# A change to a kernel

A Trainium2 kernel in raw Bass. Each change is traced through the code before it is run; then its result is given, and at the end why.

## The inputs

From the reference program:

~~~python
D_MODEL = 1024
BATCH = 1
SEQ = 512
DEPTH = 1
GRID_W = 64
CTX_LEN = 256
D_MIX = D_MODEL
RET_HEADS = 4
RET_WIDTH = D_MIX // 2
RET_DK = RET_WIDTH // RET_HEADS
RET_DV = RET_WIDTH // RET_HEADS
GLA_HEADS = 4
GLA_WIDTH = D_MIX - RET_WIDTH
GLA_DV = GLA_WIDTH // GLA_HEADS
GLA_DK = GLA_DV // 2
GLA_RANK = 16
GLA_GATE_NORM = 16.0
CHUNK = 64
ROPE_BASE = 10000.0
N_KEYS = 128
N_EXPERTS = N_KEYS * N_KEYS
PEER_HEADS = 8
PEER_TOPK = 16
PEER_DQ = 256
PEER_BLOCK = 128
N_MOD = 6
EPS = 1e-6
IN_SIZES = (RET_WIDTH, RET_WIDTH, RET_WIDTH, RET_WIDTH,
            GLA_HEADS * GLA_DK, GLA_HEADS * GLA_DK, GLA_WIDTH, GLA_WIDTH,
            GLA_RANK, GLA_RANK)
IN_COLS = sum(IN_SIZES)
F32 = jnp.float32
PLE_DIM = 256
D_MIX_2 = D_MODEL
CONV_WIDTH = D_MIX_2 // 2
CONV_HEADS = 8
POOL_WIDTH = D_MIX_2 - CONV_WIDTH
POOL_WINDOWS = (2, 4, 8, 16)
POOL_GROUP = POOL_WIDTH // len(POOL_WINDOWS)
IN_PROJ_WIDTH = 3 * CONV_WIDTH + POOL_WIDTH
CONV_K = 3
PEER_QDIM = 256
def setup_inputs(seed=0):
    out = dict(first_inputs(seed))
    for name, value in second_inputs(seed + 1).items():
        if name != "x":
            out[name + "_2"] = value
    return out
def setup_inputs(seed=0):
    import zlib
    import numpy as np
    out = dict(_drawn_inputs(seed))
    spreads = {}
    factors = {'norm1_w': 2.829,
     'gla_gk_bias_f': 3.721,
     'gla_gk_bias_b': 3.542,
     'g_ple_2': 7.811,
     'norm2_w': 2.708}
    for name, (base, spread) in spreads.items():
        noise = np.random.default_rng([zlib.crc32(name.encode()), seed]).standard_normal(out[name].shape)
        drawn = base * np.exp(spread * noise) if base else spread * noise
        out[name] = __import__('jax').numpy.asarray(drawn.astype(out[name].dtype))
    for name, factor in factors.items():
        out[name] = (out[name] * factor).astype(out[name].dtype)
    return out
~~~

## The kernel

This version passes the check below. Parts that the changes do not touch are left out, as marked.

~~~python
import numpy as np
from contextlib import ExitStack
import concourse.bass as bass
from concourse import mybir
P = 128
F32 = mybir.dt.float32
U32 = mybir.dt.uint32
ALU = mybir.AluOpType
ACT = mybir.ActivationFunctionType
AX_X = mybir.AxisListType.X
D = 1024
KT = D // P
# ... lines 13 to 25 left out
CW = 512
RING = 3
FWD, BWD = 0, 1
PH = 8
TOPK = 16
# ... lines 31 to 36 stand in the diff
TILE_ROWS = PH * TOPK
QUADS = P // 32
# ... lines 39 to 63 left out
CHUNKS = ([("w_mod", CW * i) for i in range(4)]
          + [("w_in", W_RK), ("w_mod", CW * 6), ("w_in", W_RQ), ("w_mod", CW * 7), ("w_in", W_RV), ("w_mod", CW * 8),
             ("w_in", W_GQK), ("w_mod", CW * 9), ("w_in", W_GV), ("w_mod", CW * 4), ("w_in", W_RG), ("w_mod", CW * 5),
             ("w_in", W_GG), ("w_mod", CW * 10), ("w_out", 0), ("w_mod", CW * 11), ("w_out", CW)]
# ... lines 68 to 73 left out
SUMMED_CHUNKS = (6, 7, 8, 9, 4, 5, 10, 11)
for _n in range(2):
# ... lines 76 to 82 stand in the diff
    own = lambda n: sum(slot_of(k) == slot_of(i) for k in range(n))
    return layer * own(N_ROWS) + own(i + 1)
# ... lines 85 to 113 left out
STATS = ([("n1", t) for t in range(TT)]
         + [("nf", 0), ("nf", 1), ("gm", 0), ("gm", 1), ("nf", 2), ("gm", 2), ("nf", 3), ("gm", 3)]
         + [("gf", t) for t in range(TT)]
# ... lines 117 to 123 stand in the diff
        self.names, self.who, self.rank, self.total = [], [], [], {"A": 0, "D": 0}
        self.bank, self.before, self.turn, self.last_in = [], [], 0, {}
    def add(self, name, who, bank=None):
        if bank is None:
            bank, self.turn = self.turn, (self.turn + 1) % 8
        self.bank.append(bank)
        self.before.append(self.last_in.get(bank))
        self.last_in[bank] = len(self.names)
# ... lines 132 to 135 left out
    def number(self, *name):
        return self.names.index(name)
# ... lines 138 to 140 left out
    jobs = PsumJobs()
    def tile(name, t, banks=(None, None), engines="AD"):
        for half, (who, bank) in enumerate(zip(engines, banks)):
# ... lines 144 to 218 left out
    for t, n, bank in LAST_HALVES:
# ... lines 220 to 248 left out
    for t, n, bank in LAST_HALVES:
# ... lines 250 to 272 left out
def build(nc, a, consts, inv_counts, out):
    jobs = plan_jobs()
    with ExitStack() as ctx:
        def sb(name, shape, dt=F32):
            return ctx.enter_context(nc.sbuf_tensor(name, shape, dt))
        def sem(name):
            return ctx.enter_context(nc.semaphore(name))
# ... lines 280 to 296 left out
        banks = ctx.enter_context(nc.psum_tensor("banks", [P, 8 * 512], F32))
        psum = [banks[:, 512 * i:512 * (i + 1)] for i in range(8)]
# ... lines 299 to 345 left out
        yT = hT
# ... lines 347 to 355 left out
        gate_v = at(ring, aside + 3328, IDX_HEADS, TOPK)
        spread = at(ring, aside + 3584, 8, 32)
        idx_x = at(ring, aside + 3840, QUADS * 4, 4)
        gate_x = at(ring, aside + 3904, QUADS * 4, 4)
# ... lines 360 to 383 left out
        idx_v = sb("idx_v", [P, IDX_HEADS, TOPK], U32)
# ... lines 385 to 404 left out
        bank_ready = sem("bank_ready")
        emptied = {"A": sem("act_emptied"), "D": sem("dve_emptied")}
        ident_in, const_in, vec_in, x_in, ctx_in, lg_in = sem("ident_in"), sem("const_in"), sem("vec_in"), sem("x_in"), sem("ctx_in"), sem("lg_in")
        lr_in, row_a_in, row_b_in = sem("lr_in"), sem("row_a_in"), sem("row_b_in")
        gap_zeroed = sem("gap_zeroed")
        chunk_in = [sem(f"chunk_in{i}") for i in range(RING)]
        w_mix_in, w_late_in = [sem(f"w_mix_in{i}") for i in range(3)], sem("w_late_in")
        w_q_in, w_proj_in, inv_in, pool_w_in, p_in, out_done = (sem("w_q_in"), sem("w_proj_in"), sem("inv_in"), sem("pool_w_in"), sem("p_in"),
                                                     sem("out_done"))
        silu_done, mod_step, mod_sum, gains_done, keys_in = sem("silu_done"), sem("mod_step"), sem("mod_sum"), sem("gains_done"), sem("keys_in")
        sumsq, meansq, root, rstd, rows_scaled = sem("sumsq"), sem("meansq"), sem("root"), sem("rstd"), sem("rows_scaled")
        t_sq, t_mean, t_root, t_rstd, t_diag = sem("t_sq"), sem("t_mean"), sem("t_root"), sem("t_rstd"), sem("t_diag")
        x_new = sem("x_new")
        rotating, roped = sem("rotating"), sem("roped")
        lg_act, lg_step = sem("lg_act"), sem("lg_step")
        exps, mask_step = sem("exps"), sem("mask_step")
        ones_set = sem("ones_set")
        la_abs, la_exp, la_ln, la_done = sem("la_abs"), sem("la_exp"), sem("la_ln"), sem("la_done")
        rg_silu = sem("rg_silu")
        g_sub, g_exp, g_mul, kc_mul = sem("g_sub"), sem("g_exp"), sem("g_mul"), sem("kc_mul")
        state_half, p_masked = sem("state_half"), sem("p_masked")
        head_step, head_root, y_step, y_done = sem("head_step"), sem("head_root"), sem("y_step"), sem("y_done")
        wo_mul = sem("wo_mul")
        pads_zeroed, conv_step, pool_step, pooled = sem("pads_zeroed"), sem("conv_step"), sem("pool_step"), sem("pooled")
        late_step, late_pooled = sem("late_step"), sem("late_pooled")
        w_ple_in, w_q_2_in = sem("w_ple_in"), [sem(f"w_q_2_in{i}") for i in range(4)]
        ple_mul, out_ready = sem("ple_mul"), sem("out_ready")
        row_in = [sem(f"row_in{i}") for i in range(SLOTS)]
        dotted, summed = sem("dotted"), sem("summed")
# ... lines 434 to 440 stand in the diff
        route_step = sem("route_step")
        sum_scaled = sem("sum_scaled")
        def full(eng, *name):
            n = jobs.number(*name)
            eng.wait_ge(bank_ready, n + 1)
            return psum[jobs.bank[n]]
        def empty(eng, *name):
            n = jobs.number(*name)
            eng.wait_ge(emptied[jobs.who[n]], jobs.rank[n])
        def all_empty(eng, *last):
            for w, n in jobs.upto(jobs.number(*last) + 1).items():
# ... lines 452 to 454 left out
        def chunk_read(eng, n):
            eng.wait_ge(bank_ready, jobs.number(*CHUNK_LAST_JOB[CHUNKS[n]]) + 1)
        block = ctx.enter_context(nc.Block())
        @block.sync
        def _(sp):
# ... lines 460 to 512 left out
            for i, source in enumerate((1, 3, 2)):
                sp.wait_ge(q_done, N_HEADS - PH + 2 * i + 2)
                sp.dma_start(w_mix[i], w_in_2_rows[:, :, source * CW:(source + 1) * CW]).then_inc(w_mix_in[i], 16)
            sp.wait_ge(s_done, N_HEADS)
# ... lines 517 to 545 left out
        def _(pool):
# ... lines 547 to 568 left out
            def gathers(layer, table, first_use, beside):
                n0 = layer * N_HEADS
                for i in range(N_ROWS):
                    n, k, slot = n0 + i // TOPK, i % TOPK, slot_of(i)
                    if k == 0:
                        pool.wait_ge(idx_packed, n + 1)
                    if previous(i) is None:
                        first_use(slot)
                    else:
                        pool.wait_ge(summed, layer * N_ROWS + previous(i) + 1)
# ... lines 579 to 583 left out
            def zero_pads():
                pool.wait_ge(idx_packed, N_HEADS)
                pool.wait_ge(s_done, N_HEADS)
# ... lines 587 to 607 left out
        def _(pe):
            state_pe = {"job": 0}
            def begin(*name):
                n = state_pe["job"]
                assert jobs.names[n] == name, (jobs.names[n], name)
                state_pe["job"] += 1
                if jobs.before[n] is not None:
                    empty(pe, *jobs.names[jobs.before[n]])
                return psum[jobs.bank[n]]
            def mm(o, lhsT, rhs, i, n):
                return nc.tensor.matmul(o, lhsT, rhs, start=(i == 0), stop=(i == n - 1))
            def use_chunk(name, c0):
                n = chunk_number(name, c0)
                pe.wait_ge(chunk_in[n % RING], 16 * (n // RING + 1))
                return chunk(n)
            def tile_rows(name, t):
                i = DIAGS.index((name, t))
                pe.wait_ge(t_diag, i + 1)
                for half in range(2):
# ... lines 627 to 630 left out
                    last.then_inc(bank_ready, 1)
            def to_rows(names, src, w, tiles):
                for name, t in zip(names, range(tiles)):
# ... lines 634 to 636 left out
                    last.then_inc(bank_ready, 1)
            def to_cols(names, src, w, n):
                for j, name in enumerate(names):
# ... lines 640 to 642 left out
                    last.then_inc(bank_ready, 1)
# ... lines 644 to 646 left out
            nc.tensor.transpose(o[:, 0:N_VEC], vrows[:, :], ident[0:N_VEC, 0:N_VEC]).then_inc(bank_ready, 1)
            def modulation(c):
# ... lines 649 to 652 left out
                last.then_inc(bank_ready, 1)
            def modulation_cols(c):
# ... lines 655 to 658 left out
                last.then_inc(bank_ready, 1)
# ... lines 660 to 662 left out
            def summed_cols(c):
# ... lines 664 to 666 left out
                last.then_inc(bank_ready, 1)
            def gate_row(name, n, c):
                o = begin(name, n)
                mm(o[:, :], tri(TRI_ONES), summed_chunk(c), 0, 1).then_inc(bank_ready, 1)
# ... lines 671 to 677 left out
            for k in range(KT):
# ... lines 679 to 681 left out
                last.then_inc(bank_ready, 1)
            for k in range(KT):
# ... lines 684 to 686 left out
                last.then_inc(bank_ready, 1)
# ... lines 688 to 694 left out
            def rotate(name, src):
                for h in range(HEADS):
                    o = begin(name + "rot", h)
                    empty(pe, name, h)
                    mm(o[:, :], rot, src[:, h, :], 0, 1).then_inc(bank_ready, 1)
# ... lines 700 to 703 left out
            for g in range(2):
# ... lines 705 to 708 left out
                last.then_inc(bank_ready, 1)
# ... lines 710 to 717 left out
            for h in range(HEADS):
                for j in range(TT + TC):
                    o = begin("rs", h, j)
                    keys = rkT[:, h, j * P:(j + 1) * P] if j < TT else rkTc[:, h, (j - TT) * P:(j - TT + 1) * P]
                    mm(o[:, :], keys, rqT[:, h, :], 0, 1).then_inc(bank_ready, 1)
# ... lines 723 to 728 left out
                last.then_inc(bank_ready, 1)
            summed_cols(9)
            pe.wait_ge(lr_in, 16 * 6)
            for name, src, n in (("lr", hT, L), ("lrc", hTc, LC)):
# ... lines 733 to 735 left out
                last.then_inc(bank_ready, 1)
# ... lines 737 to 740 left out
            for t in range(TT + TC):
                o = begin("la", t)
                mm(o[:, :], lrT[:, t * P:(t + 1) * P], gk_up, 0, 1).then_inc(bank_ready, 1)
# ... lines 744 to 748 left out
            last.then_inc(bank_ready, 1)
# ... lines 750 to 757 left out
            for p in range(PAIRS):
                for d in (FWD, BWD):
# ... lines 760 to 764 left out
                    last.then_inc(bank_ready, 1)
# ... lines 766 to 772 left out
                    last.then_inc(bank_ready, 1)
# ... lines 774 to 776 left out
                    last.then_inc(bank_ready, 1)
# ... lines 778 to 781 left out
                    last.then_inc(bank_ready, 1)
# ... lines 783 to 786 left out
                    last.then_inc(bank_ready, 1)
# ... lines 788 to 791 left out
                    last.then_inc(bank_ready, 1)
                    empty(pe, "kdT", p, d)
                    for s in range(TT - 1):
                        o = begin("up", p, d, s)
                        c = s if d == FWD else TT - 1 - s
                        mm(o[:, 0:256], kdT[:, i, c, :], gv[:, c, p * 256:(p + 1) * 256], 0, 1).then_inc(bank_ready, 1)
            gate_row("g1", 1, 5)
            for h in range(HEADS):
                for d in (FWD, BWD):
# ... lines 801 to 805 left out
                    last.then_inc(bank_ready, 1)
            pe.wait_ge(p_masked, 2 * HEADS)
            empty(pe, "up", 1, BWD, TT - 2)
            for c in range(TT):
                cs = slice(c * P, (c + 1) * P)
                for odd in range(2):
# ... lines 812 to 818 left out
                    last.then_inc(bank_ready, 1)
# ... lines 820 to 822 left out
            for k in range(KT):
# ... lines 824 to 828 left out
                last.then_inc(bank_ready, 1)
            def project(name, t, w, halves=(0, 1)):
                for n in halves:
                    o = begin(name, t, n)
                    for k in range(KT):
                        last = mm(o[:, :], yT[:, k, t * P:(t + 1) * P], w[n][:, k, :], k, KT)
                    last.then_inc(bank_ready, 1)
            def keys(layer, raw, groups):
                for g in groups:
# ... lines 838 to 840 left out
                    last.then_inc(bank_ready, 1)
            def quad_rows(layer, t, g, bank):
                it = layer * TT + t
                for k in range(KT):
                    tokens = hT[:, k, t * P + 32 * g:t * P + 32 * g + 32]
                    o = psum[bank + k // 4][:, (k % 4) * P:(k % 4 + 1) * P]
                    for copy in range(QUADS):
                        last = mm(o[32 * copy:32 * copy + 32, :], tokens, ident, 0, 1)
                last.then_inc(xq_last if g == 3 else xq_staged, 1)
            def peer(layer, name, start, stage_empty, beside):
                n0, i0 = layer * N_HEADS, layer * N_ROWS
                def scores_q(j):
                    n, h = n0 + j, j % PH
                    if h == 0:
                        for half in range(2):
                            empty(pe, "nt", name, j // PH, half)
                    if layer == 1:
                        pe.wait_ge(w_q_2_in[h // 2], 16)
# ... lines 859 to 865 stand in the diff
                            c0 = (2 * h + half) * P
                            last = mm(q[:, half * P:(half + 1) * P], w_q[:, k, c0:c0 + P], hT[:, k, tokens], k, KT)
                    last.then_inc(q_done, 1)
                def scores_s(j):
                    n, h = n0 + j, j % PH
                    s = psum[4 + h % 2][:, 2 * P:4 * P]
                    pe.wait_ge(q_copied, n + 1)
                    for half in range(2):
                        last = mm(s[:, half * P:(half + 1) * P], peer_qT[:, h % 2, half, :], kT[:, 2 * h + half, :], 0, 1)
                    last.then_inc(s_done, 1)
                def scores(j):
                    scores_q(j)
                    scores_s(j)
                def to_quads(o, src):
# ... lines 880 to 892 stand in the diff
                        pe.wait_ge(x_added, it + 1)
                        pe.wait_ge(xq_set, 3 * it + 3)
                    for pair in range(2):
                        pe.wait_ge(spread_set, i0 + QUADS * batch + 2 * pair + 2)
                        for c in range(2):
                            for g in (2 * pair, 2 * pair + 1):
                                i = QUADS * batch + g
                                last = nc.tensor.matmul(psum[2 + c][32 * g:32 * g + 32, :], spread[:, i % 8, :],
                                                        rows[slot_of(i)][:, D + c * CW:D + (c + 1) * CW],
                                                        start=first, stop=(batch % TILE_BATCHES == TILE_BATCHES - 1))
                                if c == 1:
                                    last.then_inc(summed, 1)
                def next_quads(t, g):
                    it = layer * TT + t
                    if g == 3:
                        pe.wait_ge(dotted, i0 + t * TILE_ROWS)
                        quad_rows(layer, t, g, 0)
                    else:
# ... lines 911 to 917 stand in the diff
                        for half in range(2):
# ... lines 919 to 921 left out
                    if batch == TILE_BATCHES * t - 1 and t < TT:
                        next_quads(t, 1)
                    if batch % TILE_BATCHES == 0:
                        next_quads(batch // TILE_BATCHES, 2)
                        next_quads(batch // TILE_BATCHES, 3)
                    j, phase = divmod(batch + 6, 3)
                    if phase == 0 and j < N_HEADS:
                        scores_q(j)
                    if phase == 1 and j < N_HEADS:
                        scores_s(j)
# ... lines 932 to 943 stand in the diff
                gate_row("g2", 1, 11)
                project("wo", 1, w, (0,))
                tile_rows("n1", 0)
                all_empty(pe, "nt", "n1", 0, 1)
                pe.wait_ge(w_q_in, 16)
# ... lines 949 to 971 stand in the diff
                return last
            def early_cols(name, j, i, loads):
                pe.wait_ge(w_mix_in[i], 16 * loads)
                o = begin(name, j)
                mix_products(o[:, 0:L - P], w_mix[i], j * P, slice(0, L - P)).then_inc(bank_ready, 1)
            def first_cols():
                for t in range(TT - 1):
# ... lines 979 to 985 stand in the diff
                pe.wait_ge(pool_w_in, 16)
                pe.wait_ge(pooled, g + 1)
                mm(o[:, 0:EARLY], pool_w[:, g, :], mix[:, 4 + g, 0:EARLY], 0, 1).then_inc(bank_ready, 1)
# ... lines 989 to 991 left out
            beside = {10: lambda: tile_rows("n1", 1), 12: lambda: tile_rows("n1", 2), 14: lambda: tile_rows("n1", 3),
                      72: lambda: rows_after(2, "gm", 0), 74: lambda: tile_rows("gm", 1), 101: lambda: rows_after(3, "gm", 2),
                      103: first_cols}
            for j in range(4):
                if j > 0:
                    beside[103 + 2 * j] = lambda j=j: early_cols("cc", j, 0, 1)
                beside[104 + 2 * j] = lambda j=j: early_cols("cv", j, 2, 1)
                beside[111 + j] = lambda j=j: early_cols("pu", j, 1, 1)
                beside[115 + j] = lambda j=j: early_cols("cb", j, 2, 2)
                beside[120 + j] = lambda j=j: early_pool(j)
# ... lines 1002 to 1005 left out
            peer(0, "n1", start_first, first_stage_empty, beside)
            def late_cols(name, w):
                o = begin(name)
# ... lines 1009 to 1015 stand in the diff
                    empty(pe, "cb", j)
                    empty(pe, "py", j)
                project("wo2", 0, w, (0,))
                tile_rows("gm", TT - 1)
                use_chunk("w_o_2", CW)
                project("wo2", 0, w, (1,))
# ... lines 1022 to 1024 left out
                use_chunk("keys_2", 0)
# ... lines 1026 to 1032 left out
                move(0)
                for n in range(2):
                    o = begin("cbL", n)
                    for j in range(2):
                        last = mix_products(o[:, j * LATE:(j + 1) * LATE], w_mix[2], (2 * n + j) * P, slice(EARLY, L))
                    last.then_inc(bank_ready, 1)
                pe.wait_ge(late_pooled, 1)
                for n in range(2):
                    o = begin("pyL", n)
                    for g in (2 * n, 2 * n + 1):
# ... lines 1043 to 1070 stand in the diff
                for t in range(TT):
                    last = nc.tensor.transpose(o[:, t * P:(t + 1) * P], p_rows[:, t, k * P:(k + 1) * P], ident)
                last.then_inc(bank_ready, 1)
            def gate(t, n):
# ... lines 1075 to 1078 left out
                o = begin("gate", t, n)
                for k in range(KT):
                    last = mm(o[:, :], hT[:, k, t * P:(t + 1) * P], w_ple[:, k, n * CW:(n + 1) * CW], k, KT)
                last.then_inc(bank_ready, 1)
            def products(t):
                pe.wait_ge(w_proj_in, 16)
# ... lines 1085 to 1091 stand in the diff
                        last = mm(o[:, :], pT[:, k, t * P:(t + 1) * P], w_proj[:, k, n * CW:(n + 1) * CW], k, 2)
                    last.then_inc(bank_ready, 1)
# ... lines 1094 to 1096 left out
            beside = {10: lambda: tile_rows("gf", 1), 12: lambda: tile_rows("gf", 2), 14: lambda: tile_rows("gf", 3),
# ... lines 1098 to 1111 left out
        def _(act):
# ... lines 1113 to 1205 left out
            for part in (slice(0, TT), slice(TT, TT + TC)):
                nc.scalar.activation(la_tmp[:, part, :], la_tmp[:, part, :], ACT.Ln, bias=1.0).then_inc(la_ln, 1)
# ... lines 1208 to 1247 left out
            for k in range(0, KT, 2):
                copy_out(yT[:, k, :], "yT", k).then_inc(emptied["A"], 1)
            def peer(layer, gelu_func, start, beside):
                n0, i0 = layer * N_HEADS, layer * N_ROWS
                def softmax_exp(j):
                    act.wait_ge(topped, n0 + j + 1)
                    nc.scalar.activation(exp_s, top2, ACT.Exp, bias=neg_max, accum_out=exp_sum).then_inc(exp_done, 1)
                def q_out(j):
                    n = n0 + j
                    act.wait_ge(q_done, n + 1)
                    nc.scalar.activation(peer_qT[:, n % 2, :, :].rearrange("p a b -> p (a b)"), psum[4 + n % 2][:, 0:2 * P],
                                         ACT.Copy).then_inc(q_copied, 1)
# ... lines 1260 to 1266 left out
                def scores_out(j):
                    q_out(j)
                    s_out(j)
                def quads_out(t, g, bank):
# ... lines 1271 to 1274 left out
                    nc.scalar.activation(xq[g], banks[:, CW * bank:CW * bank + D], ACT.Copy).then_inc(xq_set, 1)
                def gated_e32(batch):
                    n, b = n0 + batch // QUADS, batch % QUADS
                    act.wait_ge(gate_packed, n + 1)
                    for g in range(QUADS):
                        nc.scalar.activation(e32g[:, (QUADS * batch + g) % 8, :], e32, ACT.Copy,
                                             scale=gate_v[:, n % IDX_HEADS, 4 * g + b:4 * g + b + 1]).then_inc(e32_set, 1)
# ... lines 1282 to 1293 left out
                def unit(batch):
                    ends_tile = batch % TILE_BATCHES == TILE_BATCHES - 1 and batch + 1 < N_BATCH
                    t = (batch + 1) // TILE_BATCHES
                    spread_pair(2 * batch)
                    if ends_tile:
                        quads_out(t, 0, 6)
                    spread_pair(2 * batch + 1)
                    if ends_tile:
                        quads_out(t, 1, 6)
                        quads_out(t, 2, 6)
                    if batch + 1 < N_BATCH:
                        gated_e32(batch + 1)
                start(scores_out, softmax_exp, quads_out, gated_e32, unit, q_out)
                for batch in range(4, N_BATCH):
# ... lines 1308 to 1312 left out
                    if phase == 0 and j == N_HEADS:
                        softmax_exp(j - 1)
                    if phase == 1 and j < N_HEADS:
                        s_out(j)
                    if batch in beside:
                        beside[batch]()
            def start_first(scores_out, softmax_exp, quads_out, gated_e32, unit, q_out):
                added("wo", 0)
                tile_square("n1", 0)
                tile_root("n1", 0)
                for g in range(4):
                    copy_out(kT[:, 4 * g:4 * g + 4, :], "kT", 0, g).then_inc(emptied["A"], 1)
                tile_out("n1", 0, in_gain, in_shift)
# ... lines 1326 to 1340 stand in the diff
                q_out(3)
                softmax_exp(2)
            no_shift = lambda k: 0.0
            mix_gain = lambda k: col("g_mix_2", k)
            def mid_squares(name, tiles, ready):
                act.wait_ge(*ready)
                for t in tiles:
                    tile_square(name, t)
                for t in tiles:
# ... lines 1350 to 1360 left out
            def pool_rows(g):
                copy_out(yT[:, 4 + g, 0:EARLY], "py", g, scale=col("pool_scale_2", g)).then_inc(emptied["A"], 1)
# ... lines 1363 to 1390 left out
            def start_second(scores_out, softmax_exp, quads_out, gated_e32, unit, q_out):
                mid_squares("nf", (3,), (x_added, 1 + TT))
                mid_squares("gm", (3,), (x_new, TT))
                tile_out("gm", 3, mix_gain, no_shift)
                added("wo2", 0)
                tile_square("gf", 0)
                tile_root("gf", 0)
                copy_out(c_late, "ccL").then_inc(emptied["A"], 1)
                tile_out("gf", 0, ffn_gain, no_shift)
                for g in range(3):
                    copy_out(kT[:, 4 * g:4 * g + 4, :], "kT", 1, g).then_inc(emptied["A"], 1)
                empty(act, "nt", "gf", 0, 0)
                empty(act, "nt", "gf", 0, 1)
                empty(act, "cvL")
                scores_out(0)
                softmax_exp(0)
                act.wait_ge(pads_zeroed, 5)
                copy_out(u_late[:, :, 16:16 + P], "puL").then_inc(emptied["A"], 1)
                quads_out(0, 0, 0)
                gated_e32(0)
                for n in range(2):
                    o = full(act, "pyL", n)
                    for g in (2 * n, 2 * n + 1):
                        last = nc.scalar.activation(yT[:, 4 + g, EARLY:L], o[:, (g % 2) * LATE:(g % 2 + 1) * LATE], ACT.Copy,
                                                    scale=col("pool_scale_2", g))
                    last.then_inc(emptied["A"], 1)
# ... lines 1417 to 1431 stand in the diff
                    o = full(act, "gate", t, n)
# ... lines 1433 to 1461 left out
        def _(dve):
            V = nc.vector
            dve.sem_inc(x_added, 1)
            def scale_rows(tiles):
                dve.wait_ge(sumsq, len(tiles))
# ... lines 1467 to 1549 left out
            def rope(name, first):
                for h in range(HEADS):
# ... lines 1552 to 1556 left out
                    dve.wait_ge(rotating, first + h + 1)
# ... lines 1558 to 1688 left out
            for k in range(1, KT, 2):
                o = full(dve, "yT", k)
                V.tensor_copy(yT[:, k, :], o[:, :]).then_inc(emptied["D"], 1)
            empty(dve, "g1", 1)
            dve.wait_ge(gains_done, 3)
            def add_projection(layer, name, t, halves=(0, 1)):
                for n in halves:
                    o, x = full(dve, name, t, n), X[:, t, n * CW:(n + 1) * CW]
                    if layer == 0:
                        V.tensor_tensor(o[:, :], o[:, :], row_a[:, n * CW:(n + 1) * CW], ALU.mult).then_inc(wo_mul, 1)
                        dve.wait_ge(wo_mul, PROJECTED.index((t, n)) + 1)
                    V.tensor_tensor(x, o[:, :], x, ALU.add).then_inc(emptied["D"], 1)
            def peer(layer, start, beside):
                n0 = layer * N_HEADS
                def route(j, part):
# ... lines 1704 to 1722 left out
                    if part == 3:
# ... lines 1724 to 1727 left out
                        V.tensor_tensor(cand, top1[:, 0, :].unsqueeze(2).to_broadcast([P, TOPK, TOPK]),
                                        top1[:, 1, :].unsqueeze(1).to_broadcast([P, TOPK, TOPK]), ALU.add).then_inc(route_step, 1)
# ... lines 1730 to 1748 left out
                    if part == 7:
                        dve.wait_ge(topped, n + 1)
                        V.tensor_scalar(pos_ab[:, 0, :], pos_i[:, :], 4, None, ALU.logical_shift_right).then_inc(route_step, 1)
                        V.tensor_scalar(pos_ab[:, 1, :], pos_i[:, :], TOPK - 1, None, ALU.bitwise_and).then_inc(route_step, 1)
# ... lines 1753 to 1756 left out
                    if part == 8:
                        after(20)
                        V.tensor_tensor(onehot, onehot, key_f.unsqueeze(2).to_broadcast([P, 2, TOPK, TOPK]), ALU.mult
                                        ).then_inc(route_step, 1)
                    if part == 9:
# ... lines 1762 to 1766 left out
                    if part == 10:
                        after(23)
# ... lines 1769 to 1791 stand in the diff
                    if i % TILE_ROWS < QUADS:
                        if g < 3:
# ... lines 1794 to 1796 left out
                    dve.wait_ge(row_in[slot_of(i)], 16 * slot_round(layer, i))
                    u = rows[slot_of(i)][:, 0:D]
                    V.tensor_tensor_reduce(u, u, xq[g], 1.0, 0.0, ALU.mult, ALU.add, dots[:, n % 2, k:k + 1]).then_inc(dotted, 1)
                def dots_of(first, last):
                    for i in range(first, last):
                        dot(i)
                        t = i // TILE_ROWS - 1
                        if t >= 0 and i % TILE_ROWS == 1:
                            add_output(layer, t)
# ... lines 1806 to 1817 stand in the diff
                dve.wait_ge(summed, (it + 1) * TILE_ROWS)
                if layer == 0:
# ... lines 1820 to 1843 stand in the diff
                    tile_mean(name, t)
            def two_rstd(name):
# ... lines 1846 to 1888 left out
            def gate_conv(j):
                full(dve, "cb", 3)
# ... lines 1891 to 1897 stand in the diff
                      393: lambda: tile_mean("nf", 2), 397: lambda: mid_final(2),
                      401: lambda: tile_mean("gm", 2), 405: lambda: tile_rstd("gm", 2),
                      413: lambda: tile_out("gm", 2, mix_gain, None)}
            for t in (1, 2, 3):
                beside[13 + 8 * t] = lambda t=t: tile_mean("n1", t)
                beside[17 + 8 * t] = lambda t=t: tile_rstd("n1", t)
            for j in range(4):
                beside[424 + 8 * j] = lambda j=j: conv(j)
                beside[452 + 4 * j] = lambda j=j: pool_window(j)
                beside[481 + 4 * j] = lambda j=j: gate_conv(j)
            peer(0, start_first, beside)
# ... lines 1909 to 1950 left out
            def late_gate():
                full(dve, "cbL", 1)
                dve.wait_ge(conv_step, 24)
                for n in range(2):
# ... lines 1955 to 1961 stand in the diff
                add_projection(1, "wo2", 0, (1,))
# ... lines 1963 to 1975 stand in the diff
                o, x = full(dve, "pp", t, n), X[:, t, n * CW:(n + 1) * CW]
                V.tensor_tensor(o[:, :], o[:, :], ple_gate[:, t, n, :], ALU.mult).then_inc(ple_mul, 1)
                dve.wait_ge(ple_mul, 2 * t + n + 1)
                V.tensor_tensor(x, o[:, :], x, ALU.add).then_inc(emptied["D"], 1)
# ... lines 1980 to 1986 stand in the diff
                      386: lambda: tile_mean("fin", 0), 390: lambda: final(0),
                      393: lambda: tile_mean("gp", 2), 397: lambda: tile_rstd("gp", 2),
# ... lines 1989 to 1992 left out
            for t in (1, 2, 3):
                beside[13 + 8 * t] = lambda t=t: tile_mean("gf", t)
                beside[17 + 8 * t] = lambda t=t: tile_rstd("gf", t)
            peer(1, start_second, beside)
# ... lines 1997 to 2021 left out
~~~

## The check

Each version is built for the chip and then run in the instruction-level simulator with its race detector on. The run must end, and the outputs must be finite and agree with the reference within bounds. A version can fail by a data race, a semaphore race, a deadlock, NaN or inf, wrong values, a read of memory that it has not written, or a refusal by the build. The simulator fills memory that was never written with NaN and refuses most reads of bytes that still belong to an earlier tile.

## Change 1, to the kernel above

~~~diff
--- before.py
+++ after.py
@@ -31,6 +31,7 @@
 NKEYS = 128
 PQ = PH * 2 * P
 SLOTS = 8
+OPENING = 36
 N_HEADS = TT * PH
 IDX_HEADS = 16
 N_ROWS = N_HEADS * TOPK
@@ -76,7 +77,7 @@
     CHUNK_LAST_JOB.update({("w_mod", CW * (4 + _n)): ("g1", _n), ("w_mod", CW * (10 + _n)): ("g2", _n),
                            ("w_out", CW * _n): ("wo", TT - 1, _n), ("w_o_2", CW * _n): ("wo2", TT - 1, _n)})
 def slot_of(i):
-    return (4, 5, 6, 7, 0, 1, 4, 5)[i] if i < SLOTS else (i - 2) % SLOTS
+    return (4, 5, 6, 7, 0, 1)[i % 6] if i < OPENING else (i - OPENING + 2) % SLOTS
 def previous(i):
     return max((k for k in range(i) if slot_of(k) == slot_of(i)), default=None)
 def slot_round(layer, i):
@@ -117,7 +118,7 @@
          + [("gp", 0), ("gp", 1), ("fin", 0), ("gp", 2), ("fin", 1), ("fin", 2), ("gp", 3), ("fin", 3)])
 DIAGS = [s for s in STATS if s[0] not in ("nf", "fin")]
 PROJECTED = ((0, 0), (0, 1), (1, 0), (2, 0), (3, 0), (1, 1), (2, 1), (3, 1))
-ROUTE_PARTS = 11
+ROUTE_PARTS = 12
 LAST_HALVES = ((2, 0, 7), (3, 0, 6), (1, 1, 7), (2, 1, 6), (3, 1, 7))
 class PsumJobs:
     def __init__(self):
@@ -434,7 +435,8 @@
         xq_staged, xq_set, xq_last = sem("xq_staged"), sem("xq_set"), sem("xq_last")
         q_done, q_copied, s_done, s_copied = sem("q_done"), sem("q_copied"), sem("s_done"), sem("s_copied")
         topped, exp_done = sem("topped"), sem("exp_done")
-        idx_expanded, gate_expanded, moved = sem("idx_expanded"), sem("gate_expanded"), sem("moved")
+        idx_expanded, gate_expanded = sem("idx_expanded"), sem("gate_expanded")
+        idx_moved, gate_moved = sem("idx_moved"), sem("gate_moved")
         idx_packed, gate_packed = sem("idx_packed"), sem("gate_packed")
         e32_set, gelu_done, spread_set = sem("e32_set"), sem("gelu_done"), sem("spread_set")
         x_added = sem("x_added")
@@ -859,7 +861,7 @@
                     q = psum[4 + h % 2][:, 0:2 * P]
                     if j >= 2:
                         pe.wait_ge(s_copied, n - 1)
-                        pe.wait_ge(idx_packed, n - 1)
+                        pe.wait_ge(gate_packed, n - 1)
                     tokens = slice(j // PH * P, (j // PH + 1) * P)
                     for half in range(2):
                         for k in range(KT):
@@ -880,13 +882,17 @@
                     for s in range(QUADS):
                         last = nc.tensor.matmul(o[32 * s:32 * s + 32, :], e32, src[:, :, s], start=True, stop=True)
                     return last
+                def move_idx(j):
+                    n = n0 + j
+                    pe.wait_ge(idx_expanded, n + 1)
+                    to_quads(psum[4 + n % 2][:, 0:TOPK], idx_x).then_inc(idx_moved, 1)
+                def move_gate(j):
+                    n = n0 + j
+                    pe.wait_ge(gate_expanded, n + 1)
+                    to_quads(psum[4 + n % 2][:, TOPK:2 * TOPK], gate_x).then_inc(gate_moved, 1)
                 def move(j):
-                    n = n0 + j
-                    o = psum[4 + n % 2]
-                    pe.wait_ge(idx_expanded, n + 1)
-                    to_quads(o[:, 0:TOPK], idx_x)
-                    pe.wait_ge(gate_expanded, n + 1)
-                    to_quads(o[:, TOPK:2 * TOPK], gate_x).then_inc(moved, 1)
+                    move_idx(j)
+                    move_gate(j)
                 def add_up(batch):
                     it, first = layer * TT + batch // TILE_BATCHES, batch % TILE_BATCHES == 0
                     if first:
@@ -911,7 +917,7 @@
                         if g > 0:
                             pe.wait_ge(xq_set, 3 * it + g)
                         quad_rows(layer, t, g, 6)
-                start(scores_q, scores, move, add_up)
+                w = start(scores_q, scores, move, move_idx, move_gate, add_up)
                 for batch in range(4, N_BATCH):
                     t = (batch + 3) // TILE_BATCHES
                     if batch == TILE_BATCHES * t - 3 and t < TT:
@@ -932,12 +938,31 @@
                     if phase == 2 and j - 1 < N_HEADS:
                         move(j - 1)
                     add_up(batch)
+                    if batch < 8:
+                        project_part(("wo", "wo2")[layer], batch // 2, w, batch % 2)
                     if batch in beside:
                         beside[batch]()
-            w = [use_chunk("w_out", CW * n) for n in range(2)]
-            empty(pe, "yT", KT - 2)
-            empty(pe, "yT", KT - 1)
-            def start_first(scores_q, scores, move, add_up):
+            def project_part(name, t, w, part):
+                o = begin(name, t, 1) if part == 0 else psum[jobs.bank[jobs.number(name, t, 1)]]
+                for k in range(KT // 2 * part, KT // 2 * (part + 1)):
+                    last = mm(o[:, :], yT[:, k, t * P:(t + 1) * P], w[1][:, k, :], k, KT)
+                if part == 1:
+                    last.then_inc(bank_ready, 1)
+            def first_sums(name, w, scores_q, scores, move, add_up):
+                scores(1)
+                add_up(0)
+                scores(2)
+                move(1)
+                add_up(1)
+                project_part(name, 1, w, 0)
+                scores_q(3)
+                add_up(2)
+                project_part(name, 1, w, 1)
+                add_up(3)
+            def start_first(scores_q, scores, move, move_idx, move_gate, add_up):
+                w = [use_chunk("w_out", CW * n) for n in range(2)]
+                empty(pe, "yT", KT - 2)
+                empty(pe, "yT", KT - 1)
                 project("wo", 0, w)
                 pe.wait_ge(keys_in, 32)
                 keys(0, raw_keys.rearrange("p h s d -> p (h s) d"), range(4))
@@ -949,23 +974,16 @@
                 scores(0)
                 project("wo", 2, w, (0,))
                 quad_rows(0, 0, 0, 0)
+                move_idx(0)
                 quad_rows(0, 0, 1, 2)
-                move(0)
+                pe.wait_ge(idx_packed, 1)
+                move_gate(0)
                 pe.wait_ge(xq_set, 2)
                 quad_rows(0, 0, 2, 2)
                 quad_rows(0, 0, 3, 0)
                 project("wo", 3, w, (0,))
-                scores(1)
-                add_up(0)
-                project("wo", 1, w, (1,))
-                move(1)
-                scores(2)
-                add_up(1)
-                project("wo", 2, w, (1,))
-                add_up(2)
-                project("wo", 3, w, (1,))
-                scores_q(3)
-                add_up(3)
+                first_sums("wo", w, scores_q, scores, move, add_up)
+                return w
             def mix_products(o, w, c0, tokens):
                 for k in range(KT):
                     last = mm(o, w[:, k, c0:c0 + P], hT[:, k, tokens], k, KT)
@@ -979,7 +997,7 @@
                     for half in range(2):
                         empty(pe, "nt", "gm", t, half)
                 pe.wait_ge(s_copied, N_HEADS)
-                pe.wait_ge(idx_packed, N_HEADS)
+                pe.wait_ge(gate_packed, N_HEADS)
                 early_cols("cc", 0, 0, 1)
             def early_pool(g):
                 o = begin("py", g)
@@ -1009,7 +1027,7 @@
                 for j in range(4):
                     last = mix_products(o[:, j * P:(j + 1) * P], w, j * P, slice(L - P, L))
                 last.then_inc(bank_ready, 1)
-            def start_second(scores_q, scores, move, add_up):
+            def start_second(scores_q, scores, move, move_idx, move_gate, add_up):
                 w = [chunk(chunk_number("w_o_2", CW * n)) for n in range(2)]
                 use_chunk("w_o_2", 0)
                 for j in range(4):
@@ -1043,28 +1061,19 @@
                         last = mm(o[:, (g % 2) * LATE:(g % 2 + 1) * LATE], pool_w[:, g, :], mix[:, 4 + g, EARLY:L], 0, 1)
                     last.then_inc(bank_ready, 1)
                 keys(1, keys_2_rows, (3,))
-                project("wo2", 1, w, (0,))
                 for n in range(2):
                     empty(pe, "cbL", n)
                     empty(pe, "pyL", n)
                 quad_rows(1, 0, 1, 2)
-                project("wo2", 2, w, (0,))
+                project("wo2", 1, w, (0,))
                 pe.wait_ge(xq_set, 3 * TT + 2)
                 quad_rows(1, 0, 2, 2)
                 quad_rows(1, 0, 3, 0)
+                project("wo2", 2, w, (0,))
                 project("wo2", 3, w, (0,))
                 empty(pe, "cvL")
-                scores(1)
-                add_up(0)
-                project("wo2", 1, w, (1,))
-                move(1)
-                scores(2)
-                add_up(1)
-                project("wo2", 2, w, (1,))
-                add_up(2)
-                project("wo2", 3, w, (1,))
-                scores_q(3)
-                add_up(3)
+                first_sums("wo2", w, scores_q, scores, move, add_up)
+                return w
             def p_cols(k):
                 pe.wait_ge(p_in, 16)
                 o = begin("pT", k)
@@ -1085,7 +1094,7 @@
                 empty(pe, "pT", 0)
                 empty(pe, "pT", 1)
                 pe.wait_ge(s_copied, 2 * N_HEADS)
-                pe.wait_ge(idx_packed, 2 * N_HEADS)
+                pe.wait_ge(gate_packed, 2 * N_HEADS)
                 for n in range(2):
                     o = begin("pp", t, n)
                     for k in range(2):
@@ -1326,15 +1335,17 @@
                 empty(act, "nt", "n1", 0, 0)
                 empty(act, "nt", "n1", 0, 1)
                 scores_out(0)
+                softmax_exp(0)
                 quads_out(0, 0, 0)
                 quads_out(0, 1, 2)
-                softmax_exp(0)
                 quads_out(0, 2, 2)
                 gated_e32(0)
+                first_units(scores_out, softmax_exp, unit, q_out)
+            def first_units(scores_out, softmax_exp, unit, q_out):
                 scores_out(1)
                 unit(0)
+                scores_out(2)
                 softmax_exp(1)
-                scores_out(2)
                 unit(1)
                 unit(2)
                 unit(3)
@@ -1417,15 +1428,7 @@
                 copy_out(kT[:, 12:16, :], "kT", 1, 3).then_inc(emptied["A"], 1)
                 quads_out(0, 1, 2)
                 quads_out(0, 2, 2)
-                scores_out(1)
-                unit(0)
-                softmax_exp(1)
-                scores_out(2)
-                unit(1)
-                unit(2)
-                unit(3)
-                q_out(3)
-                softmax_exp(2)
+                first_units(scores_out, softmax_exp, unit, q_out)
             ple_gain = lambda k: col("g_ple_2", k)
             def gates(t):
                 for n in range(2):
@@ -1769,23 +1772,30 @@
                         V.tensor_tensor(idx_x.rearrange("p (g q) s -> p g (q s)", g=QUADS),
                                         idx_f.unsqueeze(1).to_broadcast([P, QUADS, TOPK]), in_group, ALU.mult
                                         ).then_inc(idx_expanded, 1)
+                    if part == 11:
                         dve.wait_ge(exp_done, n + 1)
                         V.reciprocal(exp_inv, exp_sum).then_inc(route_step, 1)
                         after(24)
                         V.scalar_tensor_tensor(gate_x.rearrange("p (g q) s -> p g (q s)", g=QUADS),
                                                exp_s.unsqueeze(1).to_broadcast([P, QUADS, TOPK]), exp_inv, in_group,
                                                ALU.mult, ALU.mult).then_inc(gate_expanded, 1)
-                def route_all(j):
-                    for part in range(ROUTE_PARTS):
+                def route_parts(j, first, last):
+                    for part in range(first, last):
                         route(j, part)
-                def pack(j):
+                def pack_idx(j):
                     n = n0 + j
-                    o = psum[4 + n % 2]
-                    dve.wait_ge(moved, n + 1)
+                    dve.wait_ge(idx_moved, n + 1)
                     if n >= IDX_HEADS:
                         dve.wait_ge(summed, (n + 1 - IDX_HEADS) * TOPK)
-                    V.tensor_copy(gate_v[:, n % IDX_HEADS, :], o[:, TOPK:2 * TOPK]).then_inc(gate_packed, 1)
-                    V.tensor_copy(idx_v[:, n % IDX_HEADS, :], o[:, 0:TOPK]).then_inc(idx_packed, 1)
+                    V.tensor_copy(idx_v[:, n % IDX_HEADS, :], psum[4 + n % 2][:, 0:TOPK]).then_inc(idx_packed, 1)
+                def pack_gate(j):
+                    n = n0 + j
+                    dve.wait_ge(gate_moved, n + 1)
+                    V.tensor_copy(gate_v[:, n % IDX_HEADS, :], psum[4 + n % 2][:, TOPK:2 * TOPK]).then_inc(gate_packed, 1)
+                def pack(j):
+                    dve.wait_ge(gate_moved, n0 + j + 1)
+                    pack_idx(j)
+                    pack_gate(j)
                 def dot(i):
                     n, k, g = n0 + i // TOPK, i % TOPK, i % QUADS
                     it = layer * TT + i // TILE_ROWS
@@ -1806,12 +1816,12 @@
                         if i in beside:
                             beside[i]()
                         j, part = divmod(i + 16, 12)
-                        if i >= 8 and j < N_HEADS and part < ROUTE_PARTS:
+                        if i >= 8 and j < N_HEADS:
                             route(j, part)
                         j, part = divmod(i, 12)
                         if part == 0 and 2 <= j < N_HEADS:
                             pack(j)
-                start(route_all, pack, dots_of)
+                start(route_parts, pack, pack_idx, pack_gate, dots_of)
                 dots_of(8, N_ROWS)
             def add_output(layer, t):
                 it = layer * TT + t
@@ -1820,24 +1830,27 @@
                     V.tensor_tensor(peer_sum, peer_sum, row_b[:, :], ALU.mult).then_inc(sum_scaled, 1)
                     dve.wait_ge(sum_scaled, it + 1)
                 V.tensor_tensor(X[:, t, :], peer_sum, X[:, t, :], ALU.add).then_inc(x_added, 1)
-            def first_heads(layer, name, pack, route_all, dots_of):
+            def first_heads(layer, name, tiles, pack, route_parts, dots_of):
                 dots_of(0, 4)
-                add_projection(layer, name, 3, (0,))
-                route_all(1)
-                add_projection(layer, name, 1, (1,))
-                dots_of(4, 8)
+                for t in tiles:
+                    add_projection(layer, name, t, (0,))
+                for i in range(4):
+                    route_parts(1, 3 * i, 3 * i + 3)
+                    dots_of(4 + i, 5 + i)
                 pack(1)
-            def start_first(route_all, pack, dots_of):
+            def start_first(route_parts, pack, pack_idx, pack_gate, dots_of):
                 gains, shifts = (lambda k: gain[:, 2, k:k + 1]), (lambda k: mod[:, 3 * KT + k, 0:1])
                 add_projection(0, "wo", 0)
                 tile_stats("n1", 0)
                 gate_row("g2", 1, row_b, row_b_in)
                 add_projection(0, "wo", 1, (0,))
                 tile_out("n1", 0, gains, shifts)
-                route_all(0)
+                route_parts(0, 0, ROUTE_PARTS - 1)
+                pack_idx(0)
+                route_parts(0, ROUTE_PARTS - 1, ROUTE_PARTS)
                 add_projection(0, "wo", 2, (0,))
-                pack(0)
-                first_heads(0, "wo", pack, route_all, dots_of)
+                pack_gate(0)
+                first_heads(0, "wo", (3,), pack, route_parts, dots_of)
             mix_gain = lambda k: col("g_mix_2", k)
             def two_means(name):
                 for t in range(2):
@@ -1891,7 +1904,8 @@
                 dve.wait_ge(conv_step, 12)
                 o = full(dve, "cb", j)
                 V.tensor_tensor(yT[:, j, 0:EARLY], o[:, 0:EARLY], mix[:, j, 0:EARLY], ALU.mult).then_inc(emptied["D"], 1)
-            beside = {9: lambda: add_projection(0, "wo", 2, (1,)), 12: lambda: add_projection(0, "wo", 3, (1,)),
+            beside = {13: lambda: add_projection(0, "wo", 1, (1,)), 24: lambda: add_projection(0, "wo", 2, (1,)),
+                      32: lambda: add_projection(0, "wo", 3, (1,)),
                       269: lambda: two_means("nf"), 273: lambda: mid_final(0), 274: lambda: mid_final(1),
                       281: lambda: two_means("gm"), 285: lambda: two_rstd("gm"),
                       297: lambda: tile_out("gm", 0, mix_gain, None), 305: lambda: tile_out("gm", 1, mix_gain, None),
@@ -1955,7 +1969,7 @@
                     o = full(dve, "cbL", n)
                     V.tensor_tensor(yT[:, 2 * n:2 * n + 2, EARLY:L], o[:, 0:2 * LATE].rearrange("p (j t) -> p j t", t=LATE),
                                     mix[:, 2 * n:2 * n + 2, EARLY:L], ALU.mult).then_inc(emptied["D"], 1)
-            def start_second(route_all, pack, dots_of):
+            def start_second(route_parts, pack, pack_idx, pack_gate, dots_of):
                 gains = lambda k: col("g_ffn_2", k)
                 add_projection(1, "wo2", 0, (0,))
                 tile_out("gm", 3, mix_gain, None)
@@ -1963,13 +1977,12 @@
                 tile_stats("gf", 0)
                 tile_out("gf", 0, gains, None)
                 late_conv()
-                route_all(0)
+                route_parts(0, 0, ROUTE_PARTS)
                 late_pool()
                 pack(0)
                 late_gate()
                 add_projection(1, "wo2", 1, (0,))
-                add_projection(1, "wo2", 2, (0,))
-                first_heads(1, "wo2", pack, route_all, dots_of)
+                first_heads(1, "wo2", (2, 3), pack, route_parts, dots_of)
             ple_gain = lambda k: col("g_ple_2", k)
             def add_gated(t, n):
                 empty(dve, "gate", t, n)
@@ -1980,7 +1993,8 @@
             def final(t):
                 dve.wait_ge(row_b_in, 32)
                 tile_final("fin", t, row_b[:, :], out_ready)
-            beside = {9: lambda: add_projection(1, "wo2", 2, (1,)), 12: lambda: add_projection(1, "wo2", 3, (1,)),
+            beside = {13: lambda: add_projection(1, "wo2", 1, (1,)), 24: lambda: add_projection(1, "wo2", 2, (1,)),
+                      32: lambda: add_projection(1, "wo2", 3, (1,)),
                       269: lambda: two_means("gp"), 273: lambda: two_rstd("gp"),
                       285: lambda: tile_out("gp", 0, ple_gain, None), 293: lambda: tile_out("gp", 1, ple_gain, None),
                       377: lambda: add_gated(0, 0), 379: lambda: add_gated(0, 1),
~~~

### Trace

1. The diff, in order.
   - `slot_of`: six slots for rows below 36, then `(i - 34) % 8`.
   - `ROUTE_PARTS` becomes 12.
   - `moved` splits into `idx_moved` and `gate_moved`.
   - `scores_q`, `first_cols` and the "pp" products wait on `gate_packed`.
   - PE `move` is split. `start` now returns `w`, and `project_part` runs in batches 4 to 7.
   - `first_sums` replaces both opening sequences. Layer 0 interleaves `move_idx(0)`, and layer 1 moves wo2 projections behind the quad rows.
   - ACT: `softmax_exp(0)` comes earlier, and `softmax_exp(1)` follows `scores_out(2)`.
   - DVE: part 11, `pack_idx`/`pack_gate`, `first_heads`, and beside keys 13, 24, 32 instead of 9, 12.

2. Slots. Rows 0..5 use 4,5,6,7,0,1 and row 6 uses 4 again. Row 35 uses 1, row 36 uses 2, 37 uses 3, 38 uses 4. `previous(6)` = 0, `previous(38)` = 30, `previous(43)` = 35, `previous(44)` = 36. After row 36, (i-34)%8 equals the old (i-2)%8, so row 511 is still in slot 5 and the tail seen by later ring loads is unchanged. `slot_round` recounts from `slot_of` for the DVE wait. The gather's increment lies in lines left out, and each gather to `row_in` is one per row.

3. Do slots 2 and 3 overwrite `w[1]` too early? `first_use` is left out. Its chunk map ends at ("wo", 3, 1), which now completes in PE batch 7. Row 36 is first needed at dot 36, in batch 9. Rows up to 35 need only slots 4..7, 0, 1, and every reuse is six rows back. Row 32 waits for `summed` of row 26, in batch 6. The Pool queue can therefore stop at row 36 without starving batch 7, which uses rows 28..31.

4. Job order. `begin` asserts names. The wo order was (3,0), (1,1), (2,1), (3,1). It is now (3,0), then (1,1) in `first_sums`, (2,1) in batches 4 and 5, (3,1) in batches 6 and 7. No other job begins before `tile_rows("n1", 1)` at batch 10. Layer 1 keeps keys, (1,0), (2,0), (3,0), (1,1). DVE `wo_mul` order by `PROJECTED` is (0,0),(0,1),(1,0),(2,0),(3,0),(1,1),(2,1),(3,1), which matches the new issue order.

5. Banks. (1,1) is in bank 7 after (2,0), (2,1) in bank 6 after (3,0), (3,1) in bank 7 after (1,1). Each `begin` waits for the earlier one emptied. Part 0 opens the group at k=0 and part 1 runs k=4..7 without `start`. Between them PE writes banks 2..5 only, so no other `first_mm` clears bank 6 or 7. The Trainium skill's PSUM page limits that clearing to one bank and its quadrants, which leaves the half sum intact.

6. Can the late adds form a cycle? At i=13 DVE needs (1,1), ready after `add_up(2)`'s part 1, which needs dots to 11. At i=24 it needs (2,1), issued after `add_up(5)`, dots to 23. At i=32 it needs (3,1), after `add_up(7)`, dots to 31. PE batch 6 begins (3,1) after (1,1) is emptied at i=13. Each dependency points backward. The new keys do not collide with 21, 25, 29, 33, 37, 41.

7. ACT squares of n1 tiles 1..3 sit in left-out lines. DVE means are at 21, 29, 37. A square placed after unit(5) for tile 2 and unit(7) for tile 3 is served. The printed lines do not show the batch; means at these indices suggest batches 4, 6, 8. This remains an unseen risk.

8. Opening of the sums. PE: scores(1), add_up(0), scores(2), move(1), add_up(1), scores_q(3), add_up(2). ACT: scores_out(1), unit(0), scores_out(2), softmax_exp(1), unit(1). DVE: dots 0..3, route(1) in threes with dots 4..7, pack(1). scores_q(2) needs `gate_packed` 1, done before. Part 11 of head 1 needs `exp_done` 2. ACT reaches it after scores_out(2), which needs PE scores(2), which needs only add_up(0). Even if the unseen `s_out` waits on `topped`, head 1's `topped` comes before part 11. move(1) then gets `gate_expanded` 2 before dot 7. Dots 6 and 7 need `summed` 1 and 2, from add_up(0). scores_q(3) needs `gate_packed` 2, given by pack(1) after dot 7. No cycle.

9. Steady trips, head j. Part 11 runs at i=12j-5, `move(j)` at batch 3j-1, `pack(j)` at i=12j. For j=2: 19, 5, 24. Row 24 waits for `summed` of 18, in batch 4. For j=31: part 11 at 367, batch 92, pack at 372. Row 372 reuses its slot from row 364, batch 91. Both hold.

10. Does the split of `moved` let PE write bank 4 while DVE reads it? For head 0 in layer 0, `move_gate(0)` follows `pe.wait_ge(idx_packed, 1)`. Elsewhere `pack` waits for `gate_moved` before either copy. Refilling by `scores_q` waits for `gate_packed`, the later copy of DVE. No collision opens.

11. Scratch. `idx_x` for head 1 is written after `pack_idx(0)` waited for `idx_moved`. `gate_x` for head 1 is written after `pack_gate(0)`. `zero_pads` still waits only for `idx_packed` 32, but that copy now follows `gate_moved` 32, so `gate_x` and the expanded scores are already consumed. top2 of head 2 is written after part 11 of head 1 saw `exp_done` 2. `after(24)` keeps its count, since the split moves no instruction past another route step.

12. `yT = hT`: do late projections read overwritten tokens? Each of tiles 1..3 of `hT` is rewritten only after `added` has waited for that tile's late projection to be emptied (likewise "gf"), behind its reads on PE. Layer 1 waits for cbL and pyL before all three remaining first halves.

13. Layer 1 start. (3,0) in bank 6 must await whatever held it. DVE empties wo2 (1,0) before `first_heads`, and (2,0), (3,0) after dot 3, in job order. (1,1) begins after add_up(1), past that point. `scores_q(1)` and `add_up(0)` need neither. `start_second` returns its own `w`, as `start_first` does.

14. Weighing: the riskiest new access is the gather into slots 2 and 3 beside the `w[1]` reads of batches 4..7, closed by the job wait on ("wo", 3, 1) and row 36. The unseen ACT placement of the tile squares is the residual doubt, and would be a deadlock. The forecast is that the check is passed.

Verdict before the run: it passes the check (chance of passing: 83 in 100).

### Result

The version passed the check. It also gave the right result on a Trainium2 chip.

## Why change 1 passed

A near version failed with a data race:

~~~text
PsumBankConflict: PSUM bank conflict (core 0): PE WRITE(banks) and the earlier DVE READ(banks) both use PSUM bank 5, partitions 0-31, and nothing orders them: the earlier instruction is DVE instruction #303 and engine PE is only synchronized with DVE instructions through #300.
Prior Instruction I-18453 : DVE TensorCopy wait:S[idx_moved]>=2 out=[dt.uint32@idx_v_set+16:[[256, 128], [1, 16]]] in=[dt.float32@banks_set+2560:[[4096, 128], [1, 16]]]  update:S[idx_packed]++1
[cut]
~~~

From that version to this one (the hunks that bear on the fault; 5 others are left out):

~~~diff
--- before.py
+++ after.py
@@ -977,4 +977,5 @@
                 move_idx(0)
                 quad_rows(0, 0, 1, 2)
+                pe.wait_ge(idx_packed, 1)
                 move_gate(0)
                 pe.wait_ge(xq_set, 2)
@@ -1793,4 +1794,5 @@
                     V.tensor_copy(gate_v[:, n % IDX_HEADS, :], psum[4 + n % 2][:, TOPK:2 * TOPK]).then_inc(gate_packed, 1)
                 def pack(j):
+                    dve.wait_ge(gate_moved, n0 + j + 1)
                     pack_idx(j)
                     pack_gate(j)
~~~

The easiest place to break is the split of one move into two. `move_idx` and `move_gate` write different columns of one PSUM bank, `psum[4 + n % 2]`, and of the two move semaphores `pack_idx` waits only on `idx_moved`. DVE could therefore read the indices while PE still writes the gates beside them.

The near version did this. Its message names the DVE copy into `idx_v`, waiting for `idx_moved` at least 2, that is `pack_idx(1)`. It reads from offset 2560 = 5 * 512, bank 5. The PE instruction is cut off; likely it is a product of `move_gate(1)`, since `scores_q(3)`, the next refill of bank 5, waits for `gate_packed` 2.

Here `pack` first runs `dve.wait_ge(gate_moved, n0 + j + 1)`, so both PE writes are complete before either copy. Head 0 of layer 0 skips `pack`; there `pe.wait_ge(idx_packed, 1)` holds `move_gate(0)` until the index copy is done. The version lacking only that PE wait is not run.

The deciding rule is in the message and in the Trainium skill's PSUM page: two engines on one bank and quadrant must be ordered, even on disjoint columns. Before the change, one `moved` increment after both writes gave that order.

The split half sums also hold: `project_part` resumes at k = 4 without `start`, and no printed write between touches its bank.

The trace in hindsight. The forecast was right. Step 10 decided it, naming both waits that keep the index copy and the gate write apart, and the `gate_packed` wait on the refill. Step 8 is false in "which needs only `add_up(0)`": `scores_q(2)` also waits for `s_copied` 1 and `gate_packed` 1, and `scores_s(2)` for `q_copied` 3; no cycle results. Step 11 is false in "waits only for `idx_packed` 32": the next printed line of `zero_pads` also waits for `s_done` 32; its conclusion is unaffected. Steps 3 and 7 rested partly on left-out lines, `first_use` and the ACT placement of the tile squares. The pass settles step 7's deadlock doubt. Step 14 named the gathers into slots 2 and 3 as the riskiest access, while the near version broke at the access of step 10; step 14 gives that one no place.

To carry over. When one completion semaphore over two PE writes is split in two and both results share a PSUM bank, check that the reader of the first result is ordered against the second write, by bank and quadrant and not by columns. Check each call path separately, including one that bypasses the common helper.
